# A change to a kernel

A Trainium2 kernel in Tile. Each change is traced through the code before it is run; then its result is given, and at the end why.

## The inputs

From the reference program:

~~~python
D_MODEL = 2048
BATCH = 1
SEQ = 256
DEPTH = 1
MLA_HEADS = 8
MLA_NOPE = 128
MLA_ROPE = 64
MLA_QK = MLA_NOPE + MLA_ROPE
MLA_V = 128
Q_LORA = 512
KV_LORA = 256
ROPE_THETA = 10000.0
Q_BLOCK = 128
ML_HEADS = 8
ML_DQK = 128
ML_DV = 128
ML_CONV = 4
ML_CHUNK = 64
F_BIAS_LO = 3.0
F_BIAS_HI = 6.0
MLA_W = MLA_HEADS * MLA_V
ML_W = ML_HEADS * ML_DV
N_GROUPS = 4
EXP_PER_GROUP = 8
N_EXPERTS = N_GROUPS * EXP_PER_GROUP
TOP_K = 2
D_FF_EXPERT = 512
EPS = 1e-6
IN_SIZES = (Q_LORA, KV_LORA, MLA_ROPE, 2 * ML_HEADS * ML_DQK, ML_HEADS * ML_DV, ML_W, ML_HEADS, ML_HEADS, D_MODEL, D_MODEL)
IN_COLS = Q_LORA + KV_LORA + MLA_ROPE + 2 * ML_HEADS * ML_DQK + ML_HEADS * ML_DV + ML_W + 2 * ML_HEADS + 2 * D_MODEL
kernel_name = "hybrid_mla_mlstm_hmoe_adaln"
~~~

The reference program's inputs, by name, type and shape:

~~~text
x: float32 [1, 256, 2048]
c: float32 [1, 2048]
positions: int32 [1, 256]
w_ada: float32 [1, 2048, 12288]
b_ada: float32 [1, 12288]
norm_mix_g: float32 [1, 2048]
w_in: float32 [1, 2048, 9040]
q_a_norm_g: float32 [1, 512]
w_uq: float32 [1, 512, 1536]
kv_a_norm_g: float32 [1, 256]
w_ukv: float32 [1, 256, 2048]
q_norm_g: float32 [1, 192]
k_norm_g: float32 [1, 192]
conv_w: float32 [1, 4, 2048]
conv_b: float32 [1, 2048]
b_mlstm_gates: float32 [1, 2, 8]
mlstm_norm_g: float32 [1, 1024]
w_proj_a: float32 [1, 1024, 2048]
w_proj_b: float32 [1, 1024, 2048]
w_out: float32 [1, 2048, 2048]
norm_ffn_g: float32 [1, 2048]
w_group: float32 [1, 2048, 4]
b_group: float32 [1, 4]
w_router: float32 [1, 2048, 32]
b_router: float32 [1, 32]
w_gate_e: float32 [1, 32, 2048, 512]
w_up_e: float32 [1, 32, 2048, 512]
w_down_e: float32 [1, 32, 512, 2048]
~~~

## The kernel

This version passes the check below. Parts that the changes do not touch are left out, as marked.

~~~python
from contextlib import ExitStack
import numpy as np
import concourse.bass as bass
import concourse.tile as tile
from concourse import mybir
from concourse._compat import with_exitstack
F32 = mybir.dt.float32
F32R = mybir.dt.float32r
I32 = mybir.dt.int32
U32 = mybir.dt.uint32
AF = mybir.ActivationFunctionType
ALU = mybir.AluOpType
AX = mybir.AxisListType
PSUM = bass.MemoryType.PSUM
P = 128
T = 256
D = 2048
KT = D // P
H = 8
EPS = 1e-6
NE = 32
NEG = -1.0e30
# ... lines 23 to 41 stand in the diff
ADA_SKIP = 12
HEAD_N = 7 + HEAD_QK
WHOLE = 8
def _slots(*spec):
    out, n = {}, 0
    for name, w in spec:
        out[name] = slice(n, n + w)
        n += w
    return out, n
COLS, NCOLS = _slots(("b_ada", 96), ("mix_g", 16), ("qa_g", 4), ("kva_g", 2), ("qn_g", 1), ("qr_g", 1), ("kn_g", 1),
                     ("kr_g", 1), ("conv_w", 64), ("conv_b", 16), ("ml_g", 8), ("ffn_g", 16), ("gate_b", 16),
                     ("route_b", 36), ("inv", 1), ("cond", 16))
CONST, NCONST = _slots(("ident", 128), ("ustrict", 128), ("iota1", 128), ("giota", 32), ("eiota", 32),
                       ("ltmask", 32), ("static", 32), ("ecol", 1), ("scol", 1))
MASKS, NMASKS = _slots(("causal", 128), ("mask_st", 384), ("upper", 256), ("rot", 128), ("dup", 128), ("sel8", 64), ("sel2", 8))
DENSE = 0
HEAVY = [("dense", 0)]
LIGHT = [("stack", r, 4) for r in (3, 7, 11)] + [("stack", 1, 2)] + [("stack", r, 4) for r in (15, 19, 23)]
LAST = ("stack", 27, 4)
@with_exitstack
# ... lines 62 to 68 stand in the diff
    big = ctx.enter_context(tc.tile_pool(name="big", bufs=9))
    w4 = ctx.enter_context(tc.tile_pool(name="w4", bufs=W4))
    gx = ctx.enter_context(tc.tile_pool(name="gx", bufs=8))
    def bank(name):
# ... lines 73 to 78 stand in the diff
        return x.rearrange("p a t -> p (a t)")
    def by2(x):
        return x.rearrange("p (a t) -> p a t", t=T)
    xs = keep.tile([P, KT, T], F32, name="xs")
    cols = keep.tile([P, NCOLS], F32, name="cols")
    const = keep.tile([P, NCONST], F32, name="const")
    mod = keep.tile([P, 96], F32, name="mod")
    gs = keep.tile([P, 2, KT], F32, name="gs")
# ... lines 87 to 96 left out
    def con(name, a=0, b=None, p1=P):
        s = CONST[name]
        return const[:p1, s.start + a:(s.stop if b is None else s.start + b)]
    ident = con("ident")
    crow = u8("crow")
    nc.sync.dma_start(crow[0:1], c)
    for i in range(2):
        nc.sync.dma_start(xs[:, 8 * i:8 * i + 8], xT[:, 8 * i:8 * i + 8])
# ... lines 105 to 107 left out
    cond = u8("cond")
    for i in range(4):
        s = slice(i * 512, (i + 1) * 512)
        b = bank("cb")
        pe.matmul(b, ones[0:1], crow[0:1, s], start=True, stop=True)
        act.activation(cond[:, s], b, AF.Silu)
    pool.memset(lg, NEG)
    vec.tensor_scalar(bada1, col("b_ada", 0, 96), 1.0, None, op0=ALU.add)
    def ada(i):
        raw = u8("raw")
        nc.sync.dma_start(raw, w_ada[i])
        vec.scalar_tensor_tensor(raw, raw, 1.0, cond, op0=ALU.mult, op1=ALU.mult, accum_out=mod[:, i:i + 1])
    def ada_bias(a, b):
        vec.tensor_tensor(mod[:, a:b], mod[:, a:b], col("b_ada", a, b - a), op=ALU.add)
    def ada_gain(which, k0, k1, base, g):
        s = slice(base + k0, base + k1)
        if k1 - k0 == 1:
            vec.tensor_scalar(gs[:, which, k0:k1], mod[:, s], bada1[:, s], col(g, k0), op0=ALU.add, op1=ALU.mult)
        else:
            vec.tensor_tensor(gs[:, which, k0:k1], mod[:, s], bada1[:, s], op=ALU.add)
            vec.tensor_tensor(gs[:, which, k0:k1], gs[:, which, k0:k1], col(g, k0, k1 - k0), op=ALU.mult)
# ... lines 129 to 134 stand in the diff
    masks = a1.tile([P, NMASKS], F32, name="masks")
    def msk(name, a=0, b=None, p1=P):
        s = MASKS[name]
        return masks[:p1, s.start + a:(s.stop if b is None else s.start + b)]
# ... lines 139 to 145 stand in the diff
        return by2(t2(name, dt))
    def split(raw):
        n = raw.shape[-1]
        both = w8("whl", F32R)
        hi, lo = both[:, :n], both[:, 1024:1024 + n]
        keep = tc.keep_in_program_order if pinned else lambda x: x
        keep(act.activation(hi, raw, AF.Copy))
        keep(vec.tensor_tensor(lo, raw, hi.bitcast(F32), op=ALU.subtract))
        return hi, lo
    pinned = []
    def split_act(src, name, make=None):
        hi, lo = [make(name + x, "tx" + x, F32R) if make else pair(name + x, F32R) for x in "hl"]
        act.activation(hi, src, AF.Copy)
        vec.tensor_tensor(lo, src, hi.bitcast(F32), op=ALU.subtract)
        return hi, lo
    def mm3(out, wh, wl, xh, xl, first, last):
        pe.matmul(out, wh, xh, start=first, stop=False)
        pe.matmul(out, wh, xl, start=False, stop=False)
        pe.matmul(out, wl, xh, start=False, stop=last)
    ssum = bank("ssum")
    for i in range(8):
        sq = pair("sq")
        act.activation(sq, xs[:, 2 * i:2 * i + 2], AF.Square)
        for j in range(2):
            pe.matmul(ssum[:, :T], ones, sq[:, j], start=i + j == 0, stop=i + j == 8)
    rstd = t2("rstd")
    rsqrt(rstd[:, :T], ssum[:, :T], D)
    hh = [u8("hh", F32R).rearrange("p (k t) -> p k t", t=T) for _ in range(2)]
    hl = [u8("hl", F32R).rearrange("p (k t) -> p k t", t=T) for _ in range(2)]
# ... lines 175 to 179 left out
    ada_done = {47: lambda: ada_bias(32, 48), 79: lambda: ada_gain(1, 0, KT, 64, "ffn_g"),
                63: lambda: ada_bias(48, 64), 95: lambda: ada_bias(80, 96)}
    side, pend = [], []
    ticks, headless = [0], [False, 0]
    def step():
        while side:
            try:
                next(side[0])
                return
            except StopIteration:
                side.pop(0)
    def tick():
# ... lines 192 to 195 left out
        if headless[1] > ADA_SKIP and rest_ada and (ticks[0] * ADA_NUM) // ADA_DEN > ((ticks[0] - 1) * ADA_NUM) // ADA_DEN:
            i = rest_ada.pop(0)
            ada(i)
            ada_done.get(i, lambda: None)()
    def emit():
        w, fn, after = pend.pop(0)
# ... lines 202 to 205 left out
    def push(raw, fn, after=None):
        pend.append((split(raw), fn, after))
        if len(pend) > 1:
            emit()
    def flush():
        while pend:
            emit()
    def load(src):
        raw = u8("raw")
        nc.sync.dma_start(raw, src)
        return raw
    def push_block(raw, out, kt, xh, xl, after=None):
        for h in range(kt // 8):
            def fn(wh, wl, h=h):
                for k in range(8):
                    n = h * 8 + k
                    s = slice(k * P, (k + 1) * P)
                    mm3(out, wh[:, s], wl[:, s], xh(n), xl(n), n == 0, n == kt - 1)
            push(raw[:, h * 1024:(h + 1) * 1024], fn, after if h == kt // 8 - 1 else None)
    def evac(src, name, gain=None):
        t = t2(name)
        if gain:
            act.activation(t, src, AF.Identity, scale=col(gain))
        else:
            act.activation(t, src, AF.Copy)
        return by2(t)
    def square(src):
        t = t2("sq")
        act.activation(t, src, AF.Square)
        return by2(t)
    hb = [bank("hb") for _ in range((HEAD_N + 1) // 2)]
    hblk = [hb[i // 2][:, (i % 2) * T:(i % 2 + 1) * T] for i in range(HEAD_N)]
    part = {}
    def half_pair(src, half, after):
        raw = load(src[half])
        b = bank("hp")
        for i in range(2):
            push_block(raw[:, i * 1024:(i + 1) * 1024], b[:, i * T:(i + 1) * T], 8, lambda k: hhk(k + 8 * half),
                       lambda k: hlk(k + 8 * half), (lambda: after(b)) if i else None)
    def v_half(nh, half, after):
        vb = [bank("vb") for _ in range(2)]
        for g in range(2):
            raw = load(w_mlv[nh, 2 * half + g])
            for q in range(2):
                def fn(wh, wl, n0=g * 4 + q * 2):
                    for j in range(2):
                        n = n0 + j
                        k = n + 8 * half
                        ns = slice(j * 512, j * 512 + 512)
                        for tt in range(2):
                            ts = slice(tt * P, (tt + 1) * P)
                            pe.matmul(vb[tt], hhk(k)[:, ts], wh[:, ns], start=n == 0, stop=False)
                            pe.matmul(vb[tt], hlk(k)[:, ts], wh[:, ns], start=False, stop=False)
                            pe.matmul(vb[tt], hhk(k)[:, ts], wl[:, ns], start=False, stop=n == 7)
                push(raw[:, q * 1024:(q + 1) * 1024], fn, (lambda: after(vb)) if g == 1 and q == 1 else None)
            yield
    def keep_part(*keys):
        def after(bs):
            for key, b in zip(keys, bs if isinstance(bs, list) else [bs]):
                part[key] = t2("part") if key[0] == "qk" else tx("part", "txl")[:, :512]
                act.activation(part[key], b, AF.Copy)
        return after
    def add_part(*keys, then=None):
        def after(bs):
            for key, b in zip(keys, bs if isinstance(bs, list) else [bs]):
                vec.tensor_tensor(part[key], b, part[key], op=ALU.add)
            if then:
                then()
        return after
    def first_halves():
        for i in range(6):
            half_pair(w_half[i], 0, keep_part(("qk", i)))
            yield
        for nh in range(2):
            yield from v_half(nh, 0, keep_part(("v", nh, 0), ("v", nh, 1)))
# ... lines 281 to 283 left out
    trig = t2("trig")
    cs, sn = trig[:, :T], trig[:, T:]
    def rope_tables():
        pi = a2.tile([P, T], I32, name="pi", tag="t2")
        nc.sync.dma_start(pi, pos.to_broadcast([P, T]))
        pf = t2("pf")
# ... lines 290 to 292 left out
        kq, uq = t2("kq"), t2("uq")
# ... lines 294 to 302 left out
    cq, sqc, ckv, nar, qk = [], [], [], [], [None] * 8
    def conv(i, src):
        if qk[i // 2] is None:
            qk[i // 2] = pairx("qk", "txh")
        t = qk[i // 2]
        y = t[:, i % 2]
        act.activation(y, src, AF.Identity, bias=col("conv_b", i), scale=col("conv_w", 48 + i))
        for s in (1, 2, 3):
            vec.scalar_tensor_tensor(y[:, s:], src[:, :T - s], col("conv_w", 16 * (3 - s) + i), y[:, s:],
# ... lines 312 to 314 left out
    def head_out():
        cq.extend(evac(hb[i], "cq") for i in range(2))
        ckv.append(evac(hb[2], "ckv"))
        nar.append(t2("nar"))
        act.activation(nar[0][:, :T], hblk[6], AF.Copy)
        sqc.extend(square(hb[i]) for i in range(3))
        yield
        tc.keep_in_program_order(act.activation(trig, trig, AF.Sin))
# ... lines 323 to 345 left out
        for i, (src, g, rr) in enumerate(((cq[0], "qa_g", r[:, :T]), (cq[1], "qa_g", r[:, :T]), (ckv[0], "kva_g", r[:, T:]))):
# ... lines 347 to 352 left out
    vv, kro = [], []
# ... lines 354 to 381 left out
        if which not in stat:
# ... lines 383 to 396 left out
    def q_gemm():
        for ch in (2, 0, 1):
            raw = load(w_uq[ch])
            for half in range(2):
                b = bank("qb")
                def fn(wh, wl, b=b):
                    for j in range(2):
                        for k in range(4):
                            s = slice(j * 512 + k * P, j * 512 + (k + 1) * P)
                            xh, xl = cn[k // 2]
# ... lines 407 to 417 left out
    def k_rope():
        kb = bank("kb")
# ... lines 420 to 423 left out
        kro.append(None)
        kro.append(kd[:, T:])
# ... lines 426 to 429 left out
    def qk_scale():
        rqf = rq.rearrange("p a h -> p (a h)")
        act.activation(rqf, stat["q"][:, 0:16], AF.Sqrt, bias=epsc, scale=1.0 / 192)
        row = a2.tile([8, T], F32, name="rrow", tag="t2")
        act.activation(row, stat["k"][:8, :T], AF.Sqrt, bias=epsc[:8], scale=1.0 / 192)
        vec.reciprocal(rqf, rqf)
        vec.tensor_scalar(rqf, rqf, SC, None, op0=ALU.mult)
        vec.reciprocal(row, row)
        yield
        act.activation(sel2, msk("sel2", p1=40), AF.Copy)
# ... lines 440 to 452 left out
    def kv_gemm():
        xh, xl = cn[2]
        raw = load(w_ukv[0])
        for half in range(2):
            bs = [bank("kb") for _ in range(2)]
            def fn(wh, wl, bs=bs):
                for i in range(4):
                    for k in range(2):
                        s = slice(i * 256 + k * P, i * 256 + (k + 1) * P)
                        mm3(bs[i // 2][:, (i % 2) * T:(i % 2 + 1) * T], wh[:, s], wl[:, s], xh[:, k], xl[:, k], k == 0, k == 1)
            def after(bs=bs, half=half):
                for i in range(2):
                    s = square(bs[i])
                    kn[2 * half + i] = evac(bs[i], "kn", "kn_g")
                    side.append(head_stat("k", 2 * half + i, s, kro[1]))
            push(raw[:, half * 1024:(half + 1) * 1024], fn, after)
        raw = load(w_ukv[1])
        for nh in range(2):
            vb = [bank("vb") for _ in range(2)]
            def fn(wh, wl, vb=vb):
                for k in range(2):
                    ns = slice(k * 512, k * 512 + 512)
                    for tt in range(2):
                        ts = slice(tt * P, (tt + 1) * P)
                        pe.matmul(vb[tt], xh[:, k, ts], wh[:, ns], start=k == 0, stop=False)
                        pe.matmul(vb[tt], xl[:, k, ts], wh[:, ns], start=False, stop=False)
                        pe.matmul(vb[tt], xh[:, k, ts], wl[:, ns], start=False, stop=k == 1)
# ... lines 480 to 486 stand in the diff
            push(raw[:, nh * 1024:(nh + 1) * 1024], fn, after)
    def vslice(v, st, h):
        return v[h // 4][st][:, (h % 4) * P:(h % 4 + 1) * P]
    oT = [None] * 4
    def score(out, h, ts, ns):
        pr = h // 2
        pe.matmul(out, qn[pr][:, h % 2, ts], kn[pr][:, h % 2, ns], start=True, stop=False)
        pe.matmul(out, qr[pr // 2][:, pr % 2, ts], kr[pr][:, h % 2, ns], start=False, stop=True)
    def softmax(s, h0, nh, w, tt):
        sv = s.rearrange("p (h w) -> p h w", w=w)
        mx = a1.tile([P, 8], F32, name="mx", bufs=4)
        vec.tensor_reduce(mx[:, :nh], sv, axis=AX.X, op=ALU.max)
        vec.scalar_tensor_tensor(mx[:, :nh], mx[:, :nh], -1.0, rq[:, tt, h0:h0 + nh], op0=ALU.mult, op1=ALU.mult)
        for h in range(nh):
            act.activation(sv[:, h], sv[:, h], AF.Exp, bias=mx[:, h:h + 1], scale=rq[:, tt, h0 + h:h0 + h + 1],
                           accum_out=mx[:, 4 + h:5 + h])
        vec.reciprocal(mx[:, 4:4 + nh], mx[:, 4:4 + nh])
        vec.tensor_tensor(sv, sv, mx[:, 4:4 + nh, None].to_broadcast([P, nh, w]), op=ALU.mult)
        return sv
    def attend():
        for quad in range(2):
            sb = bank("sb")
            for i in range(4):
                score(sb[:, i * P:(i + 1) * P], quad * 4 + i, slice(0, P), slice(0, P))
            s = t2("sm")
            vec.tensor_tensor(s.rearrange("p (h w) -> p h w", w=P), sb.rearrange("p (h w) -> p h w", w=P),
                              msk("causal")[:, None, :].to_broadcast([P, 4, P]), op=ALU.add)
# ... lines 514 to 516 left out
            for pr in range(2):
                hp = quad * 2 + pr
                sb = bank("sb")
                for i in range(2):
                    score(sb[:, i * T:(i + 1) * T], hp * 2 + i, slice(P, T), slice(0, T))
                s = t2("sm")
                sv, bv = by2(s), by2(sb)
                act.activation(sv[:, :, 0:P], bv[:, :, 0:P], AF.Copy)
                vec.tensor_tensor(sv[:, :, P:T], bv[:, :, P:T], msk("causal")[:, None, :].to_broadcast([P, 2, P]), op=ALU.add)
                p1.append(softmax(s, hp * 2, 2, T, 1))
                yield
            yield
            for pr in range(2):
                hp = quad * 2 + pr
                pts = []
                for i in range(2):
# ... lines 533 to 536 left out
                    pt = t2("pt")
                    act.activation(pt[:, :384], pb[:, :384], AF.Copy)
                    pts.append(pt)
# ... lines 540 to 550 left out
        for nh in range(2):
# ... lines 552 to 556 left out
    def ml_gates():
        li = a1.tile([P, 2, 8], F32, name="li")
        lf = a1.tile([P, 6, 16], F32, name="lf")
        gb = bank("gb")
# ... lines 561 to 563 left out
        gv = gb.rearrange("p (a c) -> p a c", c=P)
# ... lines 565 to 572 left out
        vec.tensor_scalar(u, e, 1.0, None, op0=ALU.add)
# ... lines 574 to 576 left out
        vec.tensor_tensor(d, d, u, op=ALU.mult)
        vec.tensor_tensor(l, l, d, op=ALU.subtract)
        vec.tensor_scalar(f, f, 0.0, None, op0=ALU.min)
        vec.tensor_tensor(nlf, l, f, op=ALU.subtract)
# ... lines 581 to 598 left out
        sc = [a2.tile([8, 384], F32, name=f"sc{i}", tag="t2") for i in range(2)]
# ... lines 600 to 619 left out
    def ml_heads():
        acol, m = ml["acol"], ml["m"]
        db = bank("db")
        for h in range(H):
# ... lines 624 to 630 left out
            dd = t2("dd")
# ... lines 632 to 647 left out
        dn = a2.tile([8, T], F32, name="dn", tag="t2")
# ... lines 649 to 651 left out
        dn = split_rows(dn)
# ... lines 653 to 677 left out
    def wide_gemm(srcs, name, xh, xl, after):
        bs = [bank(name) for _ in range(2)]
        last = 4 * len(srcs) - 1
        for g, src in enumerate(srcs):
            raw = load(src)
            for q in range(2):
# ... lines 684 to 691 left out
                push(raw[:, q * 1024:(q + 1) * 1024], fn, (lambda: after(bs)) if 4 * g + 2 * q + 1 == last else None)
    firsts, n_first = first_halves(), 0
    for k in range(KT):
        ada(16 + k)
        ada(k)
        raw = u8("raw")[:, :HEAD_N * P]
        nc.sync.dma_start(raw, w_head[k])
# ... lines 699 to 702 left out
        if k == KT - 1:
# ... lines 704 to 706 left out
        hp = t2("hp")
        vec.scalar_tensor_tensor(hp[:, :T], xs[:, k], gs[:, 0, k:k + 1], rstd[:, :T], op0=ALU.mult, op1=ALU.mult)
        if k < WHOLE:
            h = hp[:, T:]
            act.activation(h, hp[:, :T], AF.Identity, bias=mod[:, k:k + 1])
            for j in range(HEAD_N):
                pe.matmul(hblk[j], raw[:, j * P:(j + 1) * P], h, start=k == 0 and j % 2 == 0, stop=False)
            act.activation(hhk(k), h, AF.Copy)
            vec.tensor_tensor(hlk(k), h, hhk(k).bitcast(F32), op=ALU.subtract)
# ... lines 716 to 718 left out
        act.activation(hhk(k), hp[:, :T], AF.Identity, bias=mod[:, k:k + 1])
        vec.scalar_tensor_tensor(hlk(k), hp[:, :T], mod[:, k:k + 1], hhk(k).bitcast(F32), op0=ALU.add, op1=ALU.subtract)
        for j0, j1 in ((0, 6), (6, HEAD_N)):
            def fn(wh, wl, j0=j0, j1=j1, k=k):
                for j in range(j0, j1):
                    s = slice((j - j0) * P, (j - j0 + 1) * P)
                    mm3(hblk[j], wh[:, s], wl[:, s], hhk(k), hlk(k), k == 0 and j % 2 == 0,
                        k == KT - 1 and (j % 2 == 1 or j == HEAD_N - 1))
            push(raw[:, j0 * P:j1 * P], fn, after_head if k == KT - 1 and j1 == HEAD_N else None)
        while n_first < 14 * (k - 7) // 8:
            next(firsts)
            n_first += 1
    for _ in firsts:
        pass
    for i in range(6):
        half_pair(w_half[i], 1, add_part(("qk", i), then=lambda i=i: side.append(conv_pair(i))))
# ... lines 735 to 738 left out
    side += [qk_scale(), ml_gates(), attend()]
    def gate_out(pr):
        def then():
            so[pr] = part["o", pr]
            act.activation(so[pr], so[pr], AF.Sigmoid)
        return add_part(("o", pr), then=then)
    for pr in range(4):
        half_pair(w_half[6 + pr], 1, gate_out(pr))
    flush()
    side.append(ml_heads())
    mixed, gated, mxs = [None] * 4, [None] * 4, [None] * 8
# ... lines 750 to 756 stand in the diff
    def turn_over(nh):
        for j in range(2):
            b = bank("mt")
            for i in range(2):
                for tt in range(2):
                    o = i * T + tt * P
                    pe.transpose(b[:, o:o + P], gated[nh][tt][:, (2 * j + i) * P:(2 * j + i + 1) * P], ident)
            mxs[2 * nh + j] = split_act(by2(b), "mx")
    def proj(i):
        nh = i % 4
        src, w = (oT, w_pa) if i < 4 else (hm, w_pb)
        def after(bs):
            store = mixed if i < 4 else gated
            for tt in range(2):
                t = store[nh][tt]
                vec.tensor_tensor(t, bs[tt], t, op=ALU.mult)
                if i >= 4:
                    vec.tensor_tensor(t, t, mixed[nh][tt], op=ALU.add)
            if i >= 4:
                turn_over(nh)
        if nh == 0:
            while src[3] is None:
                step()
        wide_gemm([w[nh, g] for g in range(2)], "pjb", pick(src, 0), pick(src, 1), after)
    for i in range(8 + GATE_AHEAD):
        if i < 8:
            gate(i)
        if i >= GATE_AHEAD:
            proj(i - GATE_AHEAD)
    def slab(e, w, ch):
        return w[bass.ds(e, 1), ch].rearrange("a p k -> p (a k)")
    def expert_slab(r, w, ch):
# ... lines 789 to 820 stand in the diff
            else:
                cw = bank("cw")
                pe.matmul(cw[:, :T], sel_w(), weights(), start=True, stop=True)
                wt = s2("wt")
                act.activation(wt[:, :T], cw[:, :T], AF.Copy)
            for f in range(4):
                g, dst = gb[f][:, :T], at[f // 2][:, (f % 2) * T:(f % 2 + 1) * T]
                bc = bias[:, 4 * u + f:4 * u + f + 1]
                y = wt[:, T:] if u else dst
                act.activation(bc, gb[f][:, T:T + 1], AF.Copy)
                vec.tensor_tensor(y, g, rstd2, op=ALU.mult)
                if u == 0:
                    act.activation(dst, y, AF.Silu, bias=bc)
# ... lines 834 to 866 stand in the diff
    nc.scalar.dma_start(wr, w_rt)
    accs = t2("accs")
# ... lines 869 to 887 stand in the diff
    for n in range(KT):
        b = bank("wo")
        def after(b=b, n=n):
            vec.scalar_tensor_tensor(xs[:, n], b[:, :T], mod[:, 32 + n:33 + n], xs[:, n], op0=ALU.mult, op1=ALU.add)
            sq = t2("sq") if n else accs
# ... lines 893 to 917 stand in the diff
    rsqrt(rstd2, sb2[:, :T], D)
# ... lines 919 to 925 stand in the diff
    vec.tensor_scalar(lsb, lsb, lcol, None, op0=ALU.add)
    tb = bank("tb")
    for tt in range(2):
        for i, x in ((0, lsb), (2, rstd2[:36])):
# ... lines 930 to 966 stand in the diff
            for tt in range(2):
                for i in range(4):
                    pe.transpose(rb[tt][:, i * P:(i + 1) * P], xs[:, 4 * q + i, tt * P:(tt + 1) * P], ident)
            s = slice(q * 512, (q + 1) * 512)
            keep = tc.keep_in_program_order if pinned else lambda x: x
            keep(act.activation(xr[0][:, s], rb[0], AF.Copy))
            keep(vec.tensor_copy(xr[1][:, s], rb[1]))
            yield
    R = {}
    def router():
        tv = tb[:, 0:T].rearrange("p (a c) -> p a c", c=P)
        rb = col("route_b", 0, 36)
        vec.tensor_tensor(lg[:, :, 0:4], tv[:, :, 0:4], rb[:, None, 0:4].to_broadcast([P, 2, 4]), op=ALU.add)
        vec.tensor_tensor(lg[:, :, 8:40], tv[:, :, 4:36], rb[:, None, 4:36].to_broadcast([P, 2, 32]), op=ALU.add)
        rcol = small("rcol", [P, 2])
        act.activation(rcol, tb[:, T:].rearrange("p (a c) -> p a c", c=P)[:, :, 0], AF.Copy)
        R["rcol"] = rcol
        work = s2("work")
        parts, n = [], 0
        for shape in ((2, 2, 32), (2, 32), (2, 32), (2, 32), (2, 2, 8), (2, 2, 8), (2, 8), (2, 8)):
            w = int(np.prod(shape))
            pat = "p (a b c) -> p a b c" if len(shape) == 3 else "p (a b) -> p a b"
            parts.append(work[:, n:n + w].rearrange(pat, **dict(zip("abc", shape))))
# ... lines 990 to 1015 left out
        rank = small("rank", [32, 1])
        perm = small("perm", [32, 32])
# ... lines 1018 to 1020 left out
        vec.scalar_tensor_tensor(rk[:, 32:64], cnt[:, 0:32], cnt[:, 32:33], rk[:, 0:32], op0=ALU.is_gt, op1=ALU.add,
                                 accum_out=rank)
        vec.tensor_scalar(perm, con("eiota", p1=32), rank, None, op0=ALU.is_equal)
# ... lines 1024 to 1055 left out
        qT = small("qT", [32, 2, T])
# ... lines 1057 to 1069 left out
        R.update(qs=qs, qT=qT, perm=perm)
# ... lines 1071 to 1074 left out
        vec.tensor_scalar(cap, rank, 3.0, 32.0, op0=ALU.is_lt, op1=ALU.mult)
# ... lines 1076 to 1089 left out
        R.update(spill=spill, permo=permo)
        yield
    reg = {}
    def expert(r):
        if r not in reg:
            reg[r] = nc.sync.value_load(R["order"][0:1, r:r + 1], min_val=0, max_val=NE - 1)
        return reg[r]
    routed = {}
    def used(r):
        if r not in routed:
            routed[r] = nc.sync.value_load(R["order"][0:1, 32 + r:33 + r], min_val=0, max_val=2 * T) != 0
        return routed[r]
    def store(i):
        nc.sync.dma_start(outT[:, 4 * i:4 * i + 4], xs[:, 4 * i:4 * i + 4])
    def accumulate(d, src):
        vec.scalar_tensor_tensor(xs[:, d], src, mod[:, 80 + d:81 + d], xs[:, d], op0=ALU.mult, op1=ALU.add)
    def prep(r0, E):
        C = P // E
        qs = R["qs"]
        G = s2("G")
        gt = [G[:, tt * P:(tt + 1) * P] for tt in range(2)]
        gw = [G[:, T + tt * P:T + (tt + 1) * P] for tt in range(2)]
        for tt in range(2):
            g3 = gt[tt].rearrange("p (e s) -> p e s", e=E)
            vec.tensor_tensor(g3, qs[:, 0, tt, r0:r0 + E, None].to_broadcast([P, E, C]),
                              con("iota1", 0, C)[:, None, :].to_broadcast([P, E, C]), op=ALU.is_equal)
            vec.tensor_tensor(gw[tt].rearrange("p (e s) -> p e s", e=E), g3,
                              qs[:, 1, tt, r0:r0 + E, None].to_broadcast([P, E, C]), op=ALU.mult)
            vec.tensor_scalar(gt[tt], gt[tt], R["rcol"][:, tt:tt + 1], None, op0=ALU.mult)
        cb = bank("cb")
        for tt in range(2):
            pe.transpose(cb[:, tt * P:(tt + 1) * P], gw[tt], ident)
        gT = s2("gT", F32R)
        wc = mo.tile([P, 1], F32, name="wc", bufs=3)
        vec.tensor_reduce(wc, cb[:, :T], axis=AX.X, op=ALU.add)
        vec.tensor_scalar(gT[:, :T], cb[:, :T], 0.0, None, op0=ALU.is_gt)
        xg = u8("xg")
        for q in range(4):
            b = bank("xb")
            for i in range(4):
                k = 4 * q + i
                for tt in range(2):
                    pe.matmul(b[:, i * P:(i + 1) * P], xr[tt][:, k * P:(k + 1) * P], gt[tt], start=tt == 0, stop=tt == 1)
            dst = xg[:, q * 512:(q + 1) * 512]
            for i in range(4):
                k, ks = 4 * q + i, slice(i * P, (i + 1) * P)
                if i % 2:
                    vec.tensor_scalar(dst[:, ks], b[:, ks], gs[:, 1, k:k + 1], mod[:, 48 + k:49 + k], op0=ALU.mult, op1=ALU.add)
                else:
                    act.activation(dst[:, ks], b[:, ks], AF.Identity, bias=mod[:, 48 + k:49 + k], scale=gs[:, 1, k:k + 1])
        return xg, gT, wc
    pre = {}
    def together(calls):
        head = calls[-1]()
        with tc.issue_after(head.ins):
            for call in calls[:-1]:
                call()
    def stack(r0, E, last):
        C = P // E
        xg, gT, wc = pre[r0]
        ranks = range(r0, r0 + E)
        gu = [bank("gu") for _ in range(2)]
        def packed(out, x, k, ws, cut, first, stop):
            def one(j):
                return lambda: pe.matmul(out[j * C:(j + 1) * C, :], x[:, k * P + j * C:k * P + (j + 1) * C], ws[j][:, cut],
                                         start=first, stop=stop)
            return [one(j) for j in range(E)]
        for m in range(8):
            ch = 4 * (m % 2) + m // 2
            u, k0 = ch // 4, 4 * (ch % 4)
            ws = [fetch_used(expert_slab(n, w_gu, ch), n) for n in ranks]
            calls = []
            for i in range(4):
                k = k0 + i
                calls.append(packed(gu[u], xg, k, ws, slice(i * 512, (i + 1) * 512), k == 0, k == KT - 1))
# ... lines 1165 to 1169 left out
        s = s2("s")
        act.activation(s, gu[0], AF.Silu)
        vec.scalar_tensor_tensor(s, gu[1], wc, s, op0=ALU.mult, op1=ALU.mult)
# ... lines 1173 to 1176 left out
        aT = s2("aT")
        act.activation(aT, ab, AF.Copy)
        def finish(ch, yb, parts=1):
            yh, yl = s2("yh", F32R), s2("yl", F32R)
            for i in range(parts):
                s = slice(i * 512 // parts, (i + 1) * 512 // parts)
                act.activation(yh[:, s], yb[:, s], AF.Copy)
                vec.tensor_tensor(yl[:, s], yb[:, s], yh[:, s].bitcast(F32), op=ALU.subtract)
            return ch, yh, yl
        def combine(ch, yh, yl):
            for pr in range(2):
                ob = bank("ob")
                for i in range(2):
                    ds_ = slice((2 * pr + i) * P, (2 * pr + i + 1) * P)
                    o = ob[:, i * T:(i + 1) * T]
                    pe.matmul(o, yh[:, ds_], gT[:, :T], start=True, stop=False)
                    pe.matmul(o, yl[:, ds_], gT[:, :T], start=False, stop=True)
                for i in range(2):
                    accumulate(4 * ch + 2 * pr + i, ob[:, i * T:(i + 1) * T])
# ... lines 1196 to 1202 stand in the diff
            together(calls[0])
            for group in calls[1:3]:
                for call in group:
                    call()
            if final:
                for n, slot in zip(ranks, ws):
                    nc.sync.dma_start(slot[:, 3 * 512:], expert_slab(n, w_dn, ch)[:, 3 * 512:], cond=used(n))
                combine(*done)
                done = None
# ... lines 1212 to 1215 left out
            if done:
                combine(*done)
            done = finish(ch, yb, 2 if final else 1)
            if final:
                assert streams[0] is None
                for i in range(3):
                    store(i)
            yield E
        combine(*done)
        if last:
            store(3)
    route, tiles = router(), x1_rows()
    for what in FIRST:
# ... lines 1229 to 1235 stand in the diff
        pass
    pinned.clear()
# ... lines 1238 to 1244 stand in the diff
        for i in range(-1 if gen else 0, len(units)):
            if i >= 0:
                if not ready(units[i]):
                    pre[units[i][1]] = prep(*units[i][1:])
                gen = unit(units[i])
            for what in gen:
                if what != "act":
                    yield what
                else:
                    if i + 1 < len(units) and not ready(units[i + 1]):
                        pre[units[i + 1][1]] = prep(*units[i + 1][1:])
                    yield "act"
# ... lines 1257 to 1264 stand in the diff
            i = 1 - i
        got = next(streams[i], None)
        if got == "act":
# ... lines 1268 to 1279 stand in the diff
            for _ in stream([LAST]):
                pass
            for k in range(4):
                store(k)
        n_spill = nc.values_load(R["spill"][0:1, 32:33], min_val=0, max_val=NE - 1)
        with tc.For_i(0, n_spill, 1) as i:
# ... lines 1286 to 1299 stand in the diff
_TWO_PI = 2.0 * np.pi
C1 = 6.28125
C2 = float(np.float32(np.floor((_TWO_PI - C1) * 2.0 ** 21) / 2.0 ** 21))
C3 = float(np.float32(_TWO_PI - C1 - C2))
def _constants():
    k = np.zeros((P, NCONST), np.float32)
    m = np.zeros((P, NMASKS), np.float32)
# ... lines 1307 to 1332 left out
    st = np.where(e == DENSE, -1.0e6, 0.0)
# ... lines 1334 to 1337 left out
def _layout(v):
# ... lines 1339 to 1347 left out
    part = [w_in[:, o[i]:o[i + 1]] for i in range(10)]
    cq, ckv, kpe, mqk, mlv, mlo, mi, mf, ga, gb = part
    gap = np.zeros((D, 24), w_in.dtype)
    head = np.concatenate([cq, ckv, kpe, mi, gap, mf, gap, mqk[:, :P * HEAD_QK]], 1).reshape(KT, P, HEAD_N * P)
# ... lines 1352 to 1365 left out
    gu = np.concatenate([f("w_gate_e")[0], f("w_up_e")[0]], 2)
    gu = gu.reshape(NE, 4, 4, P, 2, 512).transpose(0, 4, 1, 3, 2, 5).reshape(NE, 8, P, 2048)
    dn = f("w_down_e")[0].reshape(NE, 4, P, 4, 512).transpose(0, 3, 2, 1, 4).reshape(NE, 4, P, 2048)
# ... lines 1369 to 1409 left out
def kernel(**inputs):
# ... lines 1411 to 1413 left out
    arrays, args = {}, []
    for name, a in _layout(inputs).items():
        a = np.ascontiguousarray(a)
        arrays[f"in_{name}_dram"] = a
        args.append(nc.dram_tensor(f"in_{name}_dram", a.shape, mybir.dt.from_np(a.dtype), kind="ExternalInput").ap())
    args.append(nc.dram_tensor("out_0_dram", (P, KT, T), F32, kind="ExternalOutput").ap())
# ... lines 1420 to 1424 left out
~~~

## The check

Each version is built for the chip and then run in the instruction-level simulator with its race detector on. The run must end, and the outputs must be finite and agree with the reference within bounds. A version can fail by a data race, a semaphore race, a deadlock, NaN or inf, wrong values, a read of memory that it has not written, or a refusal by the build. The simulator fills memory that was never written with NaN and refuses most reads of bytes that still belong to an earlier tile. Tile gives a tile its slot at its first write; tiles of one tag take their slots in the order in which the code first writes them, while other ready work may be reordered; a deadlock over slots is found when the kernel is built.

## Change 1, to the kernel above

~~~diff
--- before.py
+++ after.py
@@ -23,19 +23,14 @@
 HEAD_QK = 4
 A2_BUFS = 25
 B2 = 10
-SKIP = [0, 1]
-BIG2 = 4
-FIRST_RING = 6
+SKIP = [1, 2]
+BIG2 = 3
+FOR_XG = (0, 7)
 EARLY = (1, 1)
-AHEAD2 = 6
-AHEAD_B = 2
-TURN0 = 0
+BEFORE = 6
 FIRST = "prrrtrtrtrtr"
-HTURN = [1, 1]
 HEAVY_SHARE = 0.2
 W4 = 3
-AHEAD = 6
-AH0 = 0
 ADA_NUM = 2.9
 ADA_DEN = 7
 GATE_AHEAD = 4
@@ -62,7 +57,17 @@
 def decoder_layer_kernel(ctx, tc, xT, c, pos, cols_d, const_d, mask_d, w_ada, w_head, w_half, w_blk, w_mlv, w_pa, w_pb, w_out,
                          w_uq, w_ukv, w_rt, w_gu, w_dn, outT):
     nc = tc.nc
-    act, vec, pe, pool = nc.scalar, nc.vector, nc.tensor, nc.gpsimd
+    act, vec, pool = nc.scalar, nc.vector, nc.gpsimd
+    in_order = []
+    class pe:
+        @staticmethod
+        def matmul(*args, **kw):
+            ins = nc.tensor.matmul(*args, **kw)
+            return tc.keep_in_program_order(ins) if in_order else ins
+        @staticmethod
+        def transpose(*args, **kw):
+            ins = nc.tensor.transpose(*args, **kw)
+            return tc.keep_in_program_order(ins) if in_order else ins
     ctx.enter_context(tc.manual_schedule(engines={mybir.EngineType.SP}))
     keep = ctx.enter_context(tc.tile_pool(name="keep", bufs=1))
     psum = ctx.enter_context(tc.tile_pool(name="psum", bufs=8, space=PSUM))
@@ -73,6 +78,9 @@
         return psum.tile([P, 512], F32, name=name, tag="bank")
     def u8(name, dt=F32):
         return big.tile([P, 2048], dt, name=name, tag="u8")
+    def v8(name, dt=F32):
+        return late[0].tile([P, 2048], dt, name=name, tag="u8b")
+    late = []
     def w8(name, dt=F32):
         return w4.tile([P, 2048], dt, name=name, tag="w8")
     def flat(x):
@@ -129,6 +137,9 @@
     def rsqrt(out, ssum, n):
         act.activation(out, ssum, AF.Ln, bias=epsc, scale=1.0 / n)
         act.activation(out, out, AF.Exp, scale=-0.5)
+    heads = ExitStack()
+    gl = heads.enter_context(tc.tile_pool(name="gl", bufs=8, side="right"))
+    gv = heads.enter_context(tc.tile_pool(name="gv", bufs=4, side="right"))
     phase_a = ExitStack()
     a1 = phase_a.enter_context(tc.tile_pool(name="a1", bufs=1))
     a2 = phase_a.enter_context(tc.tile_pool(name="a2", bufs=A2_BUFS))
@@ -139,7 +150,7 @@
     def t2(name, dt=F32):
         return a2.tile([P, 512], dt, name=name, tag="t2")
     def tx(name, which, dt=F32):
-        return gx.tile([P, 516], dt, name=name, tag=which)
+        return (gl if which == "txl" else gx).tile([P, 516], dt, name=name, tag=which)
     def pairx(name, which, dt=F32):
         return by2(tx(name, which, dt)[:, :512])
     def pair(name, dt=F32):
@@ -480,7 +491,7 @@
             def after(vb=vb):
                 row = []
                 for tt in range(2):
-                    v = t2("vv")
+                    v = gv.tile([P, 512], F32, name="vv", tag="vv")
                     act.activation(v, vb[tt], AF.Copy)
                     row.append(v)
                 vv.append(row)
@@ -750,7 +761,7 @@
     def gate(i):
         store, nh = (mixed, i) if i < 4 else (gated, i - 4)
         def after(bs):
-            store[nh] = [t2("mx") for _ in range(2)]
+            store[nh] = [t2("mx") if i < 4 else gv.tile([P, 512], F32, name="gx", tag="vv") for _ in range(2)]
             for s, b in zip(store[nh], bs):
                 act.activation(s, b, AF.Sigmoid)
         wide_gemm([w_blk[i, g] for g in range(4)], "ga", hhk, hlk, after)
@@ -789,32 +800,22 @@
         return slab(expert(r), w, ch)
     def load_expert(e, w, ch):
         if isinstance(e, int):
-            n = ch + (0 if w is w_gu else 8)
-            return ahead[n] if n < len(ahead) else fetch(w[e, ch])
+            return ahead[ch + (0 if w is w_gu else 8)]
         return fetch(slab(e, w, ch))
-    def ahead1(gen):
-        prev = None
-        for item in gen:
-            if prev is not None:
-                yield prev
-            prev = item
-        yield prev
-    def dense(e, sel_w, weights, xh, xl):
-        W = T + 2
-        def gu(u):
+    def dense(e, sel_w, weights, xg, freed=lambda: None):
+        W = T + 1
+        for u in range(2):
+            gb = [bank("gu") for _ in range(4)]
             for ch in range(4):
                 raw = load_expert(e(), w_gu, 4 * u + ch)
-                for a in range(2):
-                    yield 4 * ch + 2 * a, split(raw[:, a * 1024:(a + 1) * 1024])
-        for u in range(2):
-            gb = [bank("gu") for _ in range(4)]
-            for k0, (wh, wl) in ahead1(gu(u)):
-                for k in (k0, k0 + 1):
+                for i in range(4):
+                    k = 4 * ch + i
                     for f in range(4):
-                        s = slice((k - k0) * 512 + f * P, (k - k0) * 512 + (f + 1) * P)
-                        mm3(gb[f][:, :W], wh[:, s], wl[:, s], xh[k // 2][:, k % 2, :W], xl[k // 2][:, k % 2, :W],
-                            k == 0, k == KT - 1)
-                yield 0.5
+                        pe.matmul(gb[f][:, :W], raw[:, i * 512 + f * P:i * 512 + (f + 1) * P], xg[k // 2][:, k % 2, :W],
+                                  start=k == 0, stop=k == KT - 1)
+                    if i == 3:
+                        freed()
+                    yield 0.25
             if u == 0:
                 at = [s2("at") for _ in range(2)]
                 bias = mo.tile([P, 8], F32, name="bias", bufs=2)
@@ -834,33 +835,24 @@
                 else:
                     vec.scalar_tensor_tensor(dst, y, bc, dst, op0=ALU.add, op1=ALU.mult)
                     vec.tensor_tensor(dst, dst, wt[:, :T], op=ALU.mult)
-        for f2 in range(2):
-            t = at[f2]
-            th, tl = s2("ath", F32R), s2("atl", F32R)
-            act.activation(th, t, AF.Copy)
-            vec.tensor_tensor(tl, t, th.bitcast(F32), op=ALU.subtract)
-            at[f2] = (th, tl)
         yield "act"
-        def dn():
-            for ch in range(4):
-                raw = load_expert(e(), w_dn, ch)
-                for a in range(2):
-                    yield 2 * ch + a, split(raw[:, a * 1024:(a + 1) * 1024])
-        for n, (wh, wl) in ahead1(dn()):
-            if n % 2 == 0:
-                bs = [bank("dd") for _ in range(2)]
-            for d in range(4):
-                o = bs[d // 2][:, (d % 2) * T:(d % 2 + 1) * T]
-                for j in range(2):
-                    f = (n % 2) * 2 + j
-                    s = slice(j * 512 + d * P, j * 512 + (d + 1) * P)
-                    fs = slice(j * T, (j + 1) * T)
-                    mm3(o, wh[:, s], wl[:, s], at[n % 2][0][:, fs], at[n % 2][1][:, fs], f == 0 and d % 2 == 0,
-                        f == 3 and d % 2 == 1)
-            if n % 2:
+        for ch in range(4):
+            raw = load_expert(e(), w_dn, ch)
+            bs = [bank("dd") for _ in range(2)]
+            for f in range(4):
                 for d in range(4):
-                    accumulate(2 * (n - 1) + d, bs[d // 2][:, (d % 2) * T:(d % 2 + 1) * T])
-            yield 0.5
+                    pe.matmul(bs[d // 2][:, (d % 2) * T:(d % 2 + 1) * T], raw[:, f * 512 + d * P:f * 512 + (d + 1) * P],
+                              at[f // 2][:, (f % 2) * T:(f % 2 + 1) * T], start=f == 0 and d % 2 == 0,
+                              stop=f == 3 and d % 2 == 1)
+                if f == 3:
+                    freed()
+                    for d in range(4):
+                        accumulate(4 * ch + d, bs[d // 2][:, (d % 2) * T:(d % 2 + 1) * T])
+                yield 0.25
+    heads.close()
+    right = ctx.enter_context(tc.tile_pool(name="right", bufs=3, side="right", reuse_waits="tile"))
+    def x8(name, dt=F32):
+        return right.tile([P, 2048], dt, name=name, tag="x8")
     while len(rest_ada) > 16:
         tick()
     wr = a1.tile([P, KT * 36], F32, name="wr")
@@ -869,19 +861,19 @@
     lb = bank("lb")
     last = {}
     ahead = []
-    def prefetch(how=load):
+    KINDS = [u8] * 3 + [x8] * 3 + [u8] * 6
+    def prefetch(make=u8):
         n = len(ahead)
-        ahead.append(how(w_gu[DENSE, n] if n < 8 else w_dn[DENSE, n - 8]))
-    xgh, xgl = [], []
-    def split_ffn(n, x, xg):
+        ahead.append(make("raw"))
+        nc.sync.dma_start(ahead[n], w_gu[DENSE, n] if n < 8 else w_dn[DENSE, n - 8])
+    xgs = []
+    def scaled(n, x):
+        if n % 2 == 0:
+            xgs.append(tx("xg", "txh").rearrange("p (k t) -> p k t", t=T + 2))
+        xg = xgs[-1][:, n % 2]
         vec.tensor_scalar(xg[:, :T], x[:, :T], gs[:, 1, n:n + 1], None, op0=ALU.mult)
-        pool.tensor_copy(xg[:, T:T + 2], mod[:, 48 + n:49 + n].to_broadcast([P, 2]))
-        if n % 2 == 0:
-            xgh.append(tx("xgh", "txh", F32R).rearrange("p (k t) -> p k t", t=T + 2))
-            xgl.append(tx("xgl", "txl", F32R).rearrange("p (k t) -> p k t", t=T + 2))
-        hi, lo = [x[-1][:, n % 2, :T + 2] for x in (xgh, xgl)]
-        act.activation(hi, xg[:, :T + 2], AF.Copy)
-        vec.tensor_tensor(lo, xg[:, :T + 2], hi.bitcast(F32), op=ALU.subtract)
+        pool.tensor_copy(xg[:, T:T + 1], mod[:, 48 + n:49 + n])
+        return xg
     def logit(n, xg):
         yield
         pe.matmul(lb[:36, :T + 1], wr[:, n * 36:(n + 1) * 36], xg[:, :T + 1], start=n == 0, stop=n == KT - 1)
@@ -893,25 +885,29 @@
             act.activation(sq[:, :T], xs[:, n], AF.Square)
             if 0 < n < KT - 1:
                 pool.tensor_tensor(accs[:, :T], accs[:, :T], sq[:, :T], op=ALU.add)
-            xg = t2("xg")
-            split_ffn(n, xs[:, n], xg)
             last[0] = sq
-            side.append(logit(n, xg))
+            side.append(logit(n, scaled(n, xs[:, n])))
             if n == KT - 4:
                 tc.keep_in_program_order(act.activation(warm, epsc, AF.Ln))
         push_block(load(w_out[n]), b[:, :T], KT, pick(mxs, 0), pick(mxs, 1), after)
-        if n >= KT - AHEAD + AH0:
-            prefetch()
+        if n >= KT - 9:
+            prefetch(KINDS[n - KT + 9])
     flush()
     first = dense(lambda: DENSE, lambda: con("ident", DENSE, DENSE + 1, p1=32).to_broadcast([32, P]),
-                  lambda: R["qT"][:, 1], xgh, xgl)
+                  lambda: R["qT"][:, 1], xgs, lambda: freed())
     while rest_ada:
         tick()
-    while len(ahead) < AHEAD2:
-        prefetch()
-    started = 0.0
+    while len(ahead) < 12:
+        prefetch(KINDS[len(ahead)])
+    through = [0]
+    ring = [w8] * W4 + [v8] * (BIG2 - 2)
+    def freed():
+        i = through[0]
+        through[0] += 1
+        if i not in FOR_XG:
+            ring.append(KINDS[i])
     for _ in range(EARLY[0]):
-        started += next(first)
+        next(first)
     sb2 = bank("ss2")
     pe.matmul(sb2[:, :T], ones, accs[:, :T], start=True, stop=False)
     pe.matmul(sb2[:, :T], ones, last[0][:, :T], start=False, stop=True)
@@ -919,7 +915,7 @@
     while side:
         step()
     for _ in range(EARLY[1]):
-        started += next(first)
+        next(first)
     act.activation(lcol, lb[:36, T:T + 1], AF.Copy)
     lsb = t2("lsb")[:36, :T]
     vec.tensor_tensor(lsb, lb[:36, :T], rstd2[:36], op=ALU.mult)
@@ -930,37 +926,33 @@
             pe.transpose(tb[:, (i + tt) * P:(i + tt) * P + 36], x[:, tt * P:(tt + 1) * P], con("ident", 0, 36, p1=36))
     phase_a.close()
     mo = ctx.enter_context(tc.tile_pool(name="mo", bufs=1, reuse_waits="tile"))
-    big2 = ctx.enter_context(tc.tile_pool(name="big2", bufs=BIG2, reuse_waits="tile"))
+    late.append(ctx.enter_context(tc.tile_pool(name="big2", bufs=BIG2, reuse_waits="tile")))
     b2 = ctx.enter_context(tc.tile_pool(name="b2", bufs=B2, reuse_waits="tile"))
     def s2(name, dt=F32):
         return b2.tile([P, 512], dt, name=name, tag="t2b")
-    def v8(name, dt=F32):
-        return big2.tile([P, 2048], dt, name=name, tag="u8b")
-    turn = [TURN0] + HTURN
     def fetch(src):
-        turn[0] += 1
-        raw = v8("rawb") if (turn[0] * turn[1]) // turn[2] > ((turn[0] - 1) * turn[1]) // turn[2] else u8("raw")
+        raw = v8("rawb")
         nc.sync.dma_start(raw, src)
         return raw
-    ring = []
-    room, borrowed = [u8] * FIRST_RING, []
+    borrowed = []
     def fetch_used(src, rank, cut=None):
-        if room:
-            make = room.pop(0)
-            ring.append(make("ring"))
+        slot = ring.pop(0)
+        new = slot in (u8, v8, w8, x8)
+        if new:
+            make, slot = slot, slot("ring")
             if make is not u8:
-                borrowed.append(ring[-1])
-            nc.sync.dma_start(ring[-1], src)
-            return ring[-1]
-        ring.append(ring.pop(0))
-        s = slice(0, cut)
-        nc.sync.dma_start(ring[-1][:, s], src[:, s], cond=used(rank))
-        return ring[-1]
+                borrowed.append(slot)
+        ring.append(slot)
+        if new:
+            assert cut is None
+            nc.sync.dma_start(slot, src)
+        else:
+            s = slice(0, cut)
+            nc.sync.dma_start(slot[:, s], src[:, s], cond=used(rank))
+        return slot
     def small(name, shape, dt=F32):
         return mo.tile(shape, dt, name=name)
     xr = [v8("xr") for _ in range(2)]
-    for _ in range(AHEAD_B):
-        prefetch(fetch)
     def x1_rows():
         for q in range(4):
             rb = [bank("rb") for _ in range(2)]
@@ -1196,7 +1188,6 @@
         done = None
         for ch in range(4):
             final = last and ch == 3
-            assert not (final and room)
             ws = [fetch_used(expert_slab(n, w_dn, ch), n, 3 * 512 if final else None) for n in ranks]
             yb = bank("yb")
             calls = [packed(yb, aT, f, ws, slice(f * 512, (f + 1) * 512), f == 0, f == 3) for f in range(4)]
@@ -1229,7 +1220,7 @@
         if what == "p":
             pinned.append(1)
         elif what == "f":
-            started += next(first)
+            next(first)
         else:
             next(route if what == "r" else tiles, None)
     for _ in (*route, *tiles):
@@ -1238,7 +1229,7 @@
     def unit(u):
         if u[0] == "dense":
             r = u[1]
-            return dense(lambda: expert(r), lambda: R["perm"][:, r:r + 1].to_broadcast([32, P]), lambda: R["qT"][:, 1], xgh, xgl)
+            return dense(lambda: expert(r), lambda: R["perm"][:, r:r + 1].to_broadcast([32, P]), lambda: R["qT"][:, 1], xgs)
         return stack(u[1], u[2], u is LIGHT[-1])
     def stream(units, gen=None):
         ready = lambda u: u[0] == "dense" or u[1] in pre
@@ -1257,8 +1248,12 @@
     heavy, light = stream(HEAVY, first), stream(LIGHT)
     n_light = 12.0 * sum(u[2] for u in LIGHT)
     n_heavy = HEAVY_SHARE * n_light
-    streams, total, done = [heavy, light], (n_heavy, n_light), [started, 0.0]
-    forced, later = [], [v8] * 2 + [w8] * W4
+    for _ in range(BEFORE):
+        next(first)
+    pre[LIGHT[0][1]] = prep(*LIGHT[0][1:])
+    in_order.append(1)
+    streams, total, done = [heavy, light], (n_heavy, n_light), [0.0, 0.0]
+    forced = []
     while any(streams):
         i = forced.pop(0) if forced else int(done[0] / total[0] > done[1] / total[1])
         if not streams[i]:
@@ -1268,12 +1263,10 @@
             forced = [1 - i] * SKIP[i]
         elif got:
             done[i] += got
-            if i == 1 and done[1] == 4 * FIRST_RING / 2:
-                room.append(u8)
-            if not streams[0] and later:
-                room.append(later.pop(0))
         else:
             streams[i] = None
+        if not streams[0]:
+            in_order.clear()
     ring[:] = [slot for slot in ring if not any(slot is b for b in borrowed)]
     with tc.If(nc.values_load(R["spill"][0:1, 33:34], min_val=0, max_val=2 * T + NE) != 0):
         with tc.If(nc.values_load(R["order"][0:1, 32 + LAST[1]:33 + LAST[1]], min_val=0, max_val=2 * T) != 0):
@@ -1286,14 +1279,13 @@
             e = nc.sync.value_load(R["spill"][0:1, bass.ds(i, 1)], min_val=0, max_val=NE - 1)
             which = s2("which")[:32, :P]
             vec.tensor_copy(which, R["permo"][:, bass.ds(i, 1)].to_broadcast([32, P]))
-            del xgh[:], xgl[:]
+            del xgs[:]
             for k in range(KT):
                 tb = bank("tb")
                 for tt in range(2):
                     pe.transpose(tb[:, tt * P:(tt + 1) * P], xr[tt][:, k * P:(k + 1) * P], ident)
-                xg = s2("xg")
-                split_ffn(k, tb, xg)
-            for _ in dense(lambda: e, lambda: which, lambda: R["qT"][:, 0], xgh, xgl):
+                scaled(k, tb)
+            for _ in dense(lambda: e, lambda: which, lambda: R["qT"][:, 0], xgs):
                 pass
             for k in range(4):
                 store(k)
~~~

### Trace

1. Hunks in order.
   - Constants: BIG2 goes 4→3, SKIP becomes [1,2], FOR_XG and BEFORE are new, and A2_BUFS stays 25.
   - `pe` becomes a wrapper that can pin PE order.
   - `v8` moves up.
   - New right-side pools: `gl` (8 × [P,516]) and `gv` (4 × [P,512]).
   - `tx` sends "txl" to `gl`.
   - `vv` and the gates 4..7 tiles move from "t2" to `gv`.
   - `dense` uses plain fp32 matmuls with W = 257 and a `freed` callback.
   - `heads.close()` is followed by `right` (3 × 8 KiB).
   - `scaled` replaces `split_ffn`.
   - KINDS spreads 12 prefetches over `u8` and `x8`.
   - `ring` holds constructors that become tiles.
   - The main loop gains BEFORE steps, an early `prep` and `in_order`.

2. `dense` operands. `xg` is a [P,516] fp32 tile seen as 2 × 258. `scaled` writes columns 0..255 with VectorE and column 256 with `pool.tensor_copy(xg[:, T:T + 1], mod[...])`. `dense` reads `:W` with W = T + 1 = 257, and `logit` reads `:T + 1`. Column 257 is never read. Output columns 0..256 fit one 512-column bank, and `gb[f][:, T:T + 1]` is column 256. In the spill loop `x` is the PSUM bank `tb`, read by VectorE, while GpSimd reads only `mod` in SBUF. These operands are legal and written.

3. Start and stop flags. Each `gb[f]` starts at k == 0 and stops at k == 15. In the down part, two d halves share a bank, with `start=f == 0 and d % 2 == 0`. The first start clears the bank's bits and d = 1 then overwrites. At f = 1 both halves add. The sums are right.

4. Who feeds `freed`? It is called at i == 3 of 8 + 4 chunks, so 12 calls match 12 KINDS entries. EARLY gives 2 steps and BEFORE 6, so 8 steps run, two chunks are freed, and `ring` holds w8, w8, w8, v8, u8. The slot of index 0 is left for the first `xg`. `def freed` stands before the first `next(first)`, so the name exists.

5. Does the second `xg` find a slot while PE is in program order? Light is chosen when 5·h > l.
   - Heavy h at each light turn: .25, 1, 1.75, 2.5, 3.25, 4.25, 5, 5.75. That takes l to 32.
   - Heavy then goes to h = 6, which is 32 steps counting the first 8, and call 7 of `freed` has run.
   - The next heavy turn gives "act", one light step is forced, and the light "act" calls `prep(LIGHT[1])`.
   - Index 7 is a `u8` that was skipped for `ring`, so a slot is released by work traced earlier.

   The exact position of the light "act" is left out, but it cannot precede m = 7.

6. `ring` by hand. m = 0 takes w8, w8, w8, v8. One v8 remains because `xr` holds two of three. m = 1 takes the u8 of index 1 and then reuses three tiles. All constructors are popped long before the last unit, since heavy ends near l = 50 of 312. `assert cut is None` is not reached in the final chunk, which takes only real tiles.

7. The `gv` count. Gates 4..7 each need two tiles, eight in all, and four slots exist. gate(7) is traced before proj(4), the first to finish with gated[0]. gate(6) and gate(7) therefore keep four "ga" banks until `turn_over(0)` and `turn_over(1)`. PE is not pinned there, so proj(2), proj(3) and proj(4) can run in the other four banks, and proj(4) then frees gated[0]. `ml_heads` also takes banks there, and its lines are largely left out. A deadlock is possible but not shown.

8. `heads.close()` comes while one push is pending, because `push` emits only at `len(pend) > 1`. The last piece of proj(7), with its `after`, touches gated[3] once `gv` is closed. The first `x8` write is at n = 10, and that piece is emitted at n = 0. The written order is benign; how the builder treats such an access is not shown.

9. Space in phase A. The new pools coexist with `keep`, `big`, `w4`, `gx`, `a1` and `a2`, since `heads.close()` comes long after `a2` opens. Bytes per partition from printed lines:
   - keep: xs 16·256·4 = 16384; cols 295·4 = 1180; const 514·4 = 2056; mod 384; gs 128. Sum 20132.
   - big 9·8192 = 73728 → 93860.
   - w4 3·8192 = 24576 → 118436.
   - gx, now only "txh": 8·2064 = 16512 → 134948.
   - gl 8·2064 = 16512 → 151460.
   - gv 4·2048 = 8192 → 159652.
   - a1: masks 1096·4 = 4384, mx 4·32 = 128, li 64, lf 384, wr 2304, sum 7264 → 166916.
   - a2 25·2048 = 51200 → 218116.

   The Trainium skill's SBUF page gives 224 KiB active less 16 KiB of DMA-descriptor scratch, about 208 KiB, which is 212992 bytes. The total is 5124 bytes over, before the tiles in the left-out lines (`ones`, `lg`, `bada1`, `rq`, `rstd2` and others).

10. Does the passing code agree with that limit? The earlier sum has no `gv`, and `gx` carried both tags: 218116 − 8192 = 209924, which is 3068 under, with the unseen tiles still to fit. Phase B before: 20132 + 73728 + 24576 + 33024 + 32768 + 20480 = 204708 plus `mo`, also just under. Both fit about 208 KiB, so that figure and the passing code agree.

11. Can some term of step 9 shrink? `A2_BUFS = 25` is a context line, and `big` stays at 9. BIG2 = 3 helps only after `phase_a.close()`. The side of the stack does not change the total. Even without `wr`, which is created after `heads.close()`, the sum is 215812. Nothing removed from phase A pays for the 8192 bytes of `gv`.

12. Phase B after: 20132 + 73728 + 24576 + 16512 + 24576 + 24576 + 20480 = 204580 plus `mo`, before padding 128 bytes less than before. That phase fits.

13. Weighing. Arithmetic, slots of `ring` and reads are consistent. The bank pressure in step 7 and the late access in step 8 are possible troubles. The phase-A total exceeds the usable partition on every schedule and is met at allocation, before anything runs. The forecast is a refusal for lack of SBUF space; the main doubt is whether the build reserves the full 16 KiB.

Verdict before the run: the build refuses it (chance of passing: 33 in 100).

### Result

The version was refused by the build.

~~~text
ValueError: Not enough space for pool "a2" with 50 kb per partition, max_allocated=0 in MemoryType.SB. There was 42.125 kb per partition left
  Pool allocated at kernel.py:145
  line 1413, in kernel: decoder_layer_kernel(tc, *args)
~~~

## Trying a fix

Step 9 found this fault: "a2" asks 50 kb for 25 slots and 42.125 kb remain, 7.875 kb short. `gv` added 8 kb without `A2_BUFS` giving any back. Four slots must go: `vv` no longer occupies that many in `a2`, and `gv` must stay to make room for `right`.

~~~diff
--- before.py
+++ after.py
@@ -22,5 +22,5 @@
 NEG = -1.0e30
 HEAD_QK = 4
-A2_BUFS = 25
+A2_BUFS = 21
 B2 = 10
 SKIP = [1, 2]
~~~

21 slots need 42 kb of 42.125. Later `right` takes 24576 bytes where `gl` and `gv` free 24704 before padding. While `vv` lives, the other tiles keep the 21 slots they had; in the projections 16 `mx` halves and two `mixed` tiles leave three. A peak before `vv` is written, in left-out lines, could exceed 21 and deadlock, and steps 7 and 8 remain open. Passing is more likely than not. Chance of passing: 72 in 100.

The patched version deadlocked.

~~~text
DeadlockException: Deadlock detected!
Tile rawb_7317 (needed by I-7318, InstDMACopy from kernel.py::935) is waiting for a slot of tag 'u8b' of pool 'big2' (bufs=3); all of that tag's slots are held by ring_6565, xr_6279, xr_6280.
If the tiles on a line above must be live at the same time, raise bufs= for their tag or give some of them another tag.
  line 1412, in kernel: with tile.TileContext(nc) as tc:
~~~

### A second try, on top of the first

The first fault is gone: every pool now opens, and a second fault it hid shows. `fetch`, asking for "rawb", finds all three `u8b` slots held: two by `xr`, one by `ring_6565`. `stream(HEAVY, first)` runs `first` and then the unit ("dense", 0). That unit's `load_expert` gets a register instead of an int, so it calls `fetch` and `v8`. `ring` took `[v8] * (BIG2 - 2)`, one slot with BIG2 = 3, and `LIGHT` reuses that tile after this load. SP order is the written order, so nothing passes the load. The repair tried here leaves `fetch` one slot. A fourth would cost 8192 bytes, and step 12's 204580 leaves about 8,250 for it and all of `mo`; the other pools are spoken for by `ring` and `prep`.

~~~diff
--- before.py
+++ after.py
@@ -901,5 +901,5 @@
         prefetch(KINDS[len(ahead)])
     through = [0]
-    ring = [w8] * W4 + [v8] * (BIG2 - 2)
+    ring = [w8] * W4
     def freed():
         i = through[0]
~~~

The third `u8b` slot now serves only "rawb". Each chunk's matmuls are written before the next chunk's load, so one slot suffices, in the spill loop too. After eight steps `ring` still has three `w8` and the `u8` of index 1, just the four that m = 0 needs at once. No space total changes. The risk is a further fault beyond this point, in bank order under `in_order` or in the spill branch, which the deadlock hid. Chance of passing: 77 in 100.

The patched version passed the check.

The run confirms both repairs together for the check; the patched version was not run on a chip. The deadlock is cured, since `fetch` has a slot that no ring tile holds, and no ordering is added. It gives up one of 14 ring tiles. Another place to mend is the end of the heavy stream, where one `v8` could join `ring`, as `later` once did; no run tested that. The pass does not show that the spill branch was taken.

## Why change 1 failed

Two rules decide the case.

Pools that are open together must fit the partition; the Trainium skill's SBUF page gives about 208 KiB usable. Before the change nothing stood for `gv`, so 25 slots of "t2" fitted.

The second rule is that a tile needs a free slot of its tag, and a slot whose tile is still to be used by work ordered after the waiting write can never come free. Here the engine order came from `tc.manual_schedule(engines={mybir.EngineType.SP})`. Before the change `BIG2 = 4` left two slots beside `xr`, and `later` let `v8` into `room` only once `streams[0]` had ended, so the heavy unit's loads kept both. The change cut `BIG2` and put a `v8` into `ring` at the start, while that unit still loaded through `fetch`.

The space fault came first and hid the slot fault.

On a chip. The build refuses this version, so no program exists and nothing reaches a chip.

The trace in hindsight. The forecast of a refusal was right. Step 9 decided it, with step 11 ruling out a saving.

The sum of 218116 is 5124 over. The 8064 bytes of the message leave 2940 for unprinted tiles and padding, if the limit is 212992 bytes. The same 2940 turns step 10's 3068 spare into 128, by the same subtraction and so as no separate check. The small remainder makes the full 16 KiB reserve likely, though the message does not state it.

Step 6 is wrong where it ends the heavy stream near l = 50. Only the `DENSE` pass ends there; the unit ("dense", 0) follows and adds 12 more, so the stream ends near l = 110. The step counted the `u8b` slots for `xr` and `ring` and left out `fetch`, so step 13 was wrong to call the slots of `ring` consistent. The second run showed that deadlock.

The patched version keeps the four `gv` slots and the place of `heads.close()`, so the troubles of steps 7 and 8 did not stop it.

To carry over. When a change moves tiles into a new pool that is open together with the old one, add up all pools open at that point and check that the sum still fits; what is over must be paid for by spare room or by a pool open at that point, such as a lower `bufs` of the old one. A saving in a pool opened only after the old one closes does not count. When a pool's `bufs` falls, list every caller that takes a slot from it, through helpers and later units too, and check that tiles kept for reuse leave one free.
